# A change to a kernel

A Trainium2 kernel in Tile. Each change is traced through the code before it is run; then its result is given, and at the end why.

## The inputs

From the reference program:

~~~python
D_MODEL = 2048
BATCH = 1
SEQ = 256
DEPTH = 1
N_HEADS = 16
QK_NOPE_DIM = 128
ROPE_DIM = 64
V_HEAD_DIM = 128
Q_LORA_RANK = 512
KV_LORA_RANK = 512
MLA_WIDTH = N_HEADS * V_HEAD_DIM
CONV_WIDTH = D_MODEL
CONV_K = 3
ROPE_THETA = 10000.0
RMS_EPS = 1e-6
BLOCK_Q = 128
IN_SPLIT = [
    Q_LORA_RANK,
    KV_LORA_RANK,
    ROPE_DIM,
    MLA_WIDTH,
    CONV_WIDTH,
    CONV_WIDTH,
    CONV_WIDTH,
    CONV_WIDTH,
    D_MODEL,
    D_MODEL,
]
IN_TOTAL = sum(IN_SPLIT)
kernel_name = "hybrid_mla_shortconv_gated_merge"
_drawn_inputs = setup_inputs
def setup_inputs(seed: int = 0) -> dict:
    key = jax.random.key(seed)
    ks = jax.random.split(key, 16)
    f32 = jnp.float32
    def w(k, shape, fan_in):
        return jax.random.normal(k, shape, f32) * (fan_in ** -0.5)
    def gain(k, n):
        return 1.0 + 0.02 * jax.random.normal(k, (n,), f32)
    x = jax.random.normal(ks[0], (BATCH, SEQ, D_MODEL), f32)
    start = jax.random.randint(ks[1], (BATCH, 1), 0, 1024, dtype=jnp.int32)
    positions = start + jnp.arange(SEQ, dtype=jnp.int32)[None, :]
    return {
        "x": x,
        "positions": positions,
        "pre_norm_g": gain(ks[2], D_MODEL),
        "w_in": w(ks[3], (D_MODEL, IN_TOTAL), D_MODEL),
        "q_a_norm_g": gain(ks[4], Q_LORA_RANK),
        "w_q_b": w(ks[5], (Q_LORA_RANK, N_HEADS * (QK_NOPE_DIM + ROPE_DIM)), Q_LORA_RANK),
        "kv_a_norm_g": gain(ks[6], KV_LORA_RANK),
        "w_kv_b": w(ks[7], (KV_LORA_RANK, N_HEADS * (QK_NOPE_DIM + V_HEAD_DIM)), KV_LORA_RANK),
        "conv_w": w(ks[8], (CONV_K, CONV_WIDTH), CONV_K),
        "w_o_mla": w(ks[9], (MLA_WIDTH, D_MODEL), MLA_WIDTH),
        "w_o_conv": w(ks[10], (CONV_WIDTH, D_MODEL), CONV_WIDTH),
        "w_out": w(ks[11], (D_MODEL, D_MODEL), D_MODEL),
        "post_norm_g": gain(ks[12], D_MODEL),
    }
def setup_inputs(seed=0):
    import zlib
    import numpy as np
    out = dict(_drawn_inputs(seed))
    spreads = {}
    factors = {'q_a_norm_g': 8.0, 'kv_a_norm_g': 8.0, 'post_norm_g': 4.103}
    for name, (base, spread) in spreads.items():
        noise = np.random.default_rng([zlib.crc32(name.encode()), seed]).standard_normal(out[name].shape)
        drawn = base * np.exp(spread * noise) if base else spread * noise
        out[name] = __import__('jax').numpy.asarray(drawn.astype(out[name].dtype))
    for name, factor in factors.items():
        out[name] = (out[name] * factor).astype(out[name].dtype)
    return out
~~~

## The kernel

This version passes the check below. Parts that the changes do not touch are left out, as marked.

~~~python
import math
from contextlib import ExitStack
import numpy as np
import concourse.bass as bass
import concourse.tile as tile
from concourse import mybir
from concourse._compat import with_exitstack
from concourse.masks import make_causal_mask, make_identity
F32 = mybir.dt.float32
F32R = mybir.dt.float32r
I32 = mybir.dt.int32
AF = mybir.ActivationFunctionType
ALU = mybir.AluOpType
PSUM = bass.MemoryType.PSUM
P = 128
S = 256
NT = S // P
D = 2048
KD = D // P
H = 16
DN = 128
DR = 64
DV = 128
R = 512
KR = R // P
HG = 2
NG = H // HG
HV = 4
NV = H // HV
EPS = 1e-6
SCALE = 1.0 / math.sqrt(DN + DR)
MASKED = -3e38
UNIT = 2048
LINE = 32
HALF = UNIT // 2
SQ = S // 4
XW = S + R
PAIRS = KD // 2
FAST = (0, 3, 5, 7)
PV = {}
_at = 0
for _name, _n in (
    ("pre_g", KD), ("q_g", KR), ("kv_g", KR),
    ("freq", 1), ("sign", 1),
):
    PV[_name] = (_at, _n)
    _at += _n
PV_N = _at
def _two_pi():
    from fractions import Fraction
    return Fraction("6.28318530717958647692528676655900576839433879875021164195")
def _parts_exact(bits, n):
    from fractions import Fraction
    x = _two_pi()
    out = []
    for _ in range(n):
        e = math.frexp(float(x))[1]
        q = Fraction(2) ** (e - bits)
        c = (x / q).__floor__() * q
        out.append(float(c))
        x -= c
    return out
FINE = _parts_exact(9, 7)
COARSE = _parts_exact(16, 3)
_terms = [(2.0**29 * c, 0, c) for c in FINE] + [(2.0**14 * c, 1, c) for c in FINE]
TERMS = [(w, c) for m, w, c in sorted(_terms, reverse=True) if m > 2.0**-29]
@with_exitstack
def tile_layer(ctx: ExitStack, tc: tile.TileContext, xw, w0, xb, x, pos, pvec, post_g, wc, wz, wcv, wkr, wqk, wqr, wv, cwr, wd, wp, wo, out):
    nc = tc.nc
    def matmul(*a, **kw):
        return tc.keep_in_program_order(nc.tensor.matmul(*a, **kw))
    const = ctx.enter_context(tc.tile_pool(name="const", bufs=1))
    top = ctx.enter_context(tc.tile_pool(name="top", bufs=1, side="right"))
    ssq = top.tile([P, NT, LINE // 2], F32, name="ssq")
    part = top.tile([P, LINE], F32, name="part")[:, :NT]
    row_s = [top.tile([P, LINE], F32, name=f"fss{t}")[:, :1] for t in range(NT)]
    row_r = [top.tile([P, LINE], F32, name=f"frr{t}")[:, :1] for t in range(NT)]
    ident = top.tile([P, P], F32, name="ident")
    top.tile([P, 184 - P], F32, name="top_pad")
    wpool = ctx.enter_context(tc.tile_pool(name="wpool", bufs=1))
    psum = ctx.enter_context(tc.tile_pool(name="psum", bufs=1, space=PSUM))
    dram = ctx.enter_context(tc.tile_pool(name="dram", bufs=1, space=bass.MemoryType.DRAM))
    plan = []
    def add(ap, width=UNIT):
        plan.append((ap, width))
        return len(plan) - 1
    u_qa = [add(xw[i - 3] if i > 2 else None, 2 * XW) for i in range(KD // 2)]
    u_ckv = [add(wc[k]) for k in range(4)]
    u_kr = add(wkr, HALF)
    u_gate, u_head, u_grp = [[0] * 4 for _ in range(NV)], [[0] * 4 for _ in range(H)], {}
    made = {h: [] for h in range(H)}
    for h in range(H):
        g, second = divmod(h, HG)
        if g + 1 < NG:
            made[h].append(("a" if second else "r", g + 1))
    first = [("a", 0), ("r", 0), ("v", 0)]
    order = []
    for h in range(H):
        if h % HV == 0:
            order += [("z", 4 * (h // HV) + i) for i in range(3)]
            order += [("v", h // HV)] if h else []
            order += [("z", 4 * (h // HV) + 3)]
        order += (first if h == 0 else []) + [(h, 0), (h, 1), (h, 2)] + made[h] + [(h, 3)]
    for i, j in order:
        if i == "z":
            u_gate[j // 4][j % 4] = add(wz[j // 4, j % 4])
        elif i in ("a", "r", "v"):
            u_grp[i, j] = add({"a": wqk, "r": wqr, "v": wv}[i][j], R if i == "r" else UNIT)
        else:
            u_head[i][j] = add(wcv[i, j])
    pair_order = {(n, c): list(range(PAIRS)) for n in range(4) for c in range(2)}
    pair_order[0, 0] = [1, 2, 4, 0, 6, 3, 5, 7]
    for b in ((1, 0), (1, 1)):
        pair_order[b] = [0, 1, 3, 2, 5, 4, 7, 6]
    pair_order[2, 1] = [0, 1, 2, 4, 3, 6, 5, 7]
    pair_order[3, 0] = [0, 1, 3, 4, 2, 6, 5, 7]
    pair_order[3, 1] = [0, 1, 3, 4, 2, 6, 5, 7]
    fast = {(n, c): FAST[: {(0, 0): 2, (0, 1): 3}.get((n, c), 4)] for n in range(2) for c in range(2)}
    fast.update({(n, c): (4, 6) if n == 2 else (2, 5) for n in (2, 3) for c in range(2)})
    u_d, seven = {}, set()
    for n in range(4):
        for c in range(2):
            for k in pair_order[n, c]:
                u_d[n, c, k] = add(wd[n, c, k])
                if k in fast[n, c]:
                    seven.add(u_d[n, c, k])
    out_fast = (5, 7)
    u_pair, u_out = {}, {}
    for k in range(PAIRS):
        u_pair[k] = add(wp[k])
        if k == PAIRS // 2 - 1:
            u_out.update({(2, kk): add(wo[0, kk]) for kk in (0, 1)})
    seven.update(u_pair[k] for k in out_fast)
    u_out.update({(2, kk): add(wo[0, kk]) for kk in (2, 3)})
    u_out.update({(3, kk): add(wo[1, kk]) for kk in range(4)})
    raws, splits, early = {}, {}, {}
    done = {"raw": 0, "split": 0}
    def load_raw(i):
        ap, w = plan[i]
        t = early.get(i)
        if t is None:
            t = wpool.tile([P, UNIT], F32, name=f"raw{i}", tag="raw", bufs=3)
        if i == 0:
            pieces = [(S, XW, w0), (XW, 2 * XW, xb[0])]
        elif i in (1, 2):
            pieces = [(j * XW, (j + 1) * XW, xb[2 * i - 1 + j]) for j in range(2)]
        else:
            pieces = [(0, w, ap)]
        for a, b, piece in pieces:
            nc.sync.dma_start(out=t[:, a:b], in_=piece)
        raws[i] = t
        if i == u_qa[5]:
            tc.keep_in_program_order(nc.sync.dma_start(out=tables_pi, in_=pos))
        if i == u_ckv[1]:
            tc.keep_in_program_order(nc.sync.dma_start(out=x_tok, in_=x))
    def split_unit(i):
        t, w = raws.pop(i), plan[i][1]
        parts = []
        if i == u_kr:
            t = t[:, :w].rearrange("p (k c) -> p k c", k=KD)
            for h in range(2):
                both = wpool.tile([P, HALF], F32R, name=f"whi{i}_{h}", tag="whi", bufs=5)
                both = both[:, :].rearrange("p (k j c) -> p k j c", k=KD // 2, j=2)
                ks = slice(h * KD // 2, (h + 1) * KD // 2)
                split_act(both[:, :, 0], both[:, :, 1], t[:, ks])
                parts.append(both.rearrange("p k j c -> p k (j c)"))
            splits[i] = parts
            return
        if i <= u_qa[-1]:
            hi, lo = (wpool.tile([P, HALF], F32R, name=f"{o}{i}", tag=o, bufs=5) for o in ("whi", "wlo"))
            for j in range(2):
                k, o = 2 * i + j, j * XW
                src = x_first if k == 0 else t[:, o : o + S]
                split_scaled(x_both, src, k)
                split_act(hi[:, j * R : (j + 1) * R], lo[:, j * R : (j + 1) * R], t[:, o + S : o + XW], True)
            splits[i] = [(hi, lo)]
            return
        if i in seven:
            splits[i] = split_seven(i, t)
            return
        for h in range(0, w, HALF):
            n = min(HALF, w - h)
            if u_out[3, 0] <= i < u_out[3, 3]:
                pool = op if i == u_out[3, 0] else op_w
                hi, lo = (pool.tile([P, HALF], F32R, name=f"w{o}{i}_{h}") for o in ("hi", "lo"))
            else:
                hi = wpool.tile([P, HALF], F32R, name=f"whi{i}_{h}", tag="whi", bufs=5)
                lo = wpool.tile([P, HALF], F32R, name=f"wlo{i}_{h}", tag="wlo", bufs=5)
            split_act(hi[:, :n], lo[:, :n], t[:, h : h + n], i == u_head[0][1], i in (u_grp["r", 0], u_grp["v", 0], u_head[0][0]))
            parts.append((hi, lo))
        splits[i] = parts
    def split_seven(i, t):
        hi, lo = (wpool.tile([P, HALF], F32R, name=f"{o}{i}", tag=o, bufs=5) for o in ("whi", "wlo"))
        hi2, lo2 = part_hi(f"ph{i}"), part_lo(f"pl{i}")
        ta, tb = (sums(f"ts{i}_{j}") for j in range(2))
        ha, hb = (sums_hi(f"th{i}_{j}") for j in range(2))
        la, lb = (sums_lo(f"tl{i}_{j}") for j in range(2))
        plus = lambda o, a, b: nc.vector.tensor_tensor(o, a, b, op=ALU.add)
        two = lambda a: a.rearrange("p (j c) -> p j c", j=2)
        plus(two(ta[:, :]), two(t[:, :HALF]), t[:, 3 * R :].unsqueeze(1).to_broadcast([P, 2, R]))
        plus(tb[:, :R], ta[:, :R], t[:, R:HALF])
        plus(tb[:, R:], tb[:, :R], t[:, HALF : 3 * R])
# ... lines 203 to 205 left out
        split_act(hb[:, :], lb[:, :], tb[:, :])
        f = lambda a: (a[:, :R], a[:, R:])
        (b11, b22), (t1, t3), (t2, t4) = (list(zip(f(h), f(l))) for h, l in ((hi, lo), (ha, la), (hb, lb)))
        return {"b11": b11, "b22": b22, "b21": (hi2[:, :], lo2[:, :]), "t1": t1, "t2": t2, "t3": t3, "t4": t4}
    def ahead(i, raw=3, split=1):
        while done["raw"] < min(i + raw, len(plan)):
            load_raw(done["raw"])
            done["raw"] += 1
        while done["split"] < min(i + 1 + split, len(plan)):
            while done["raw"] <= done["split"]:
                load_raw(done["raw"])
                done["raw"] += 1
            split_unit(done["split"])
            done["split"] += 1
    def take(i):
        ahead(i)
        parts = splits.pop(i)
        if i in seven:
            return parts
        def piece(j, n):
            o = j * n
            h, o = o // HALF, o % HALF
            return parts[h][0][:, o : o + n], parts[h][1][:, o : o + n]
        return piece
    def bank(name, tag="mm", bufs=4):
        return psum.tile([P, 512], F32, name=name, tag=tag, bufs=bufs)
    def product(ps, a, b, first, last):
        (ah, al), (bh, bl) = a, b
        matmul(ps, ah, bh, start=first, stop=False)
        matmul(ps, ah, bl, start=False, stop=False)
        matmul(ps, al, bh, start=False, stop=last)
    def first_parts(blocks):
        for ps, w, both, first, _ in blocks:
            matmul(ps[:, :], w[0], both, start=first, stop=False)
    def second_parts(blocks):
        for ps, w, both, _, last in blocks:
            matmul(ps[:, :S], w[1], both[:, :S], start=False, stop=last)
    def split_act(hi, lo, src, keep=False, later=False):
        a = nc.scalar.activation(hi, src, AF.Copy)
        b = nc.vector.tensor_tensor(lo, src, hi.bitcast(F32), op=ALU.subtract)
        if keep:
            tc.keep_in_program_order(a)
        if keep or later:
            tc.keep_in_program_order(b)
    pv = const.tile([P, -(-PV_N // LINE) * LINE + S], F32, name="pv")
    nc.scalar.dma_start(out=pv[:, :], in_=pvec)
    x_first = pv[:, -(-PV_N // LINE) * LINE :]
    def col(name, k=0):
        o, _ = PV[name]
        return pv[:, o + k : o + k + 1]
    mhalf = const.tile([P, 1], F32, name="mhalf")
    nc.gpsimd.memset(mhalf[:, :], -0.5)
    hpi = const.tile([P, 1], F32, name="hpi")
    nc.gpsimd.memset(hpi[:, :], math.pi / 2)
    warm = const.tile([P, 1], F32, name="warm")
# ... lines 261 to 265 left out
    const.tile([P, LINE - 8 + 112], F32, name="const_pad")
    low = const.tile([P, HALF], F32, name="low", tag="low", bufs=1)
    cos_t, sin_t, r_x = (low[:, i * S : (i + 1) * S] for i in range(3))
    r_both = const.tile([P, LINE], F32, name="r_both")
    nc.gpsimd.memset(r_both[:, :], 0.0)
    r_col, r_sq = r_both[:, :NT], r_both[:, NT : 2 * NT]
    main = ctx.enter_context(ExitStack())
    hp = main.enter_context(tc.tile_pool(name="hp", bufs=1))
    x_both = hp.tile([P, KD, 2 * S], F32R, name="x_both")
    mix = {k: hp.tile([P, 2, 4 * P], F32R, name=f"mix{k}") for k in FAST[:2]}
    qa_parts = [hp.tile([P, 2, 2 * S], F32R, name=f"qa{i}", tag=f"qa{i}", bufs=1) for i in range(2)]
    cstack, astack = (main.enter_context(ExitStack()) for _ in range(2))
    cv_pool = cstack.enter_context(tc.tile_pool(name="cv_pool", bufs=1, side="right"))
    cv_f = cv_pool.tile([P, KD, S], F32, name="cv_f")
    at_pool = astack.enter_context(tc.tile_pool(name="at_pool", bufs=1, side="right"))
    at_f = at_pool.tile([P, H, S], F32, name="at_f")
    lstack, bstack = (main.enter_context(ExitStack()) for _ in range(2))
    lp = lstack.enter_context(tc.tile_pool(name="lp", bufs=1, side="right"))
    bp = bstack.enter_context(tc.tile_pool(name="bp", bufs=1, side="right"))
    ckv_both = bp.tile([P, KR, 2 * S], F32R, name="ckv")
    def qa(k):
        return qa_parts[k // 2][:, k % 2]
    def ckv(k):
        return ckv_both[:, k]
    kr = bp.tile([P, 2, S], F32R, name="kr")
    mask = bp.tile([P, 3 * P], F32, name="mask")
# ... lines 292 to 300 left out
    def temp(name, shape=(P, S), dt=F32, bufs=2, tag=None):
        tag, n = tag or name.rstrip("0123456789_"), shape[-1]
        if n % LINE == 0:
            return (lp if tag in ("cw", "mv1x", "mv2x") else bp).tile(list(shape), dt, name=name, tag=tag, bufs=bufs)
        return bp.tile([P, -(-n // LINE) * LINE], dt, name=name, tag=tag, bufs=bufs)[:, :n]
    def turned(src, via, n, far=None, queue=nc.gpsimd):
# ... lines 307 to 309 left out
        if far is None:
            far = dram.tile([P, P * n], F32, name="far", tag=f"far{n}", bufs=4)[:, :]
        def go():
            f = far.rearrange("(q y) (i m) -> i y q m", q=4, i=4)
            for i in range(4):
                m = via[32 * i : 32 * i + 32, :].rearrange("y (q m) -> y q m", q=4)
                tc.keep_in_program_order(queue.dma_start(out=f[i], in_=m))
        def come(dst):
            tc.keep_in_program_order(queue.dma_start(out=dst, in_=far))
        return go, come
    def by_rows(t, n):
        return t.rearrange("p (i k x) -> p k i x", i=4, k=n)
    def quarters(t):
        return t.rearrange("p k (i x) -> p k i x", i=4)
    def split_scaled(dst, src, k):
        if k < 2:
            a = nc.vector.tensor_scalar(dst[:, k, :S], src, col("pre_g", k), None, op0=ALU.mult)
        else:
            a = nc.scalar.activation(dst[:, k, :S], src, AF.Copy, scale=col("pre_g", k))
        tc.keep_in_program_order(a)
        tc.keep_in_program_order(
            nc.vector.scalar_tensor_tensor(
                dst[:, k, S:], src, col("pre_g", k), dst[:, k, :S].bitcast(F32), op0=ALU.mult, op1=ALU.subtract
            )
        )
    def squares(name, chunks):
        ss = temp(f"ss_{name}", (P, NT), tag="rms_s")
        for t, (src, junk) in enumerate(chunks):
            a = nc.scalar.activation(junk, src, AF.Square, accum_out=ss[:, t : t + 1])
            if name == "x":
                tc.keep_in_program_order(a)
        return ss
    def inverse_root(r, v):
        tc.keep_in_program_order(
            nc.gpsimd.tensor_tensor(r, v, mhalf[:, :].to_broadcast([P, NT]), op=ALU.pow)
        )
    def input_norm():
# ... lines 347 to 354 left out
        far = dram.tile([NT, S // NT], F32, name="far_r")
        rows_of = rt[:, :].rearrange("(q y) x -> y q x", q=4)
        for t in range(NT):
            tc.keep_in_program_order(
                nc.gpsimd.dma_start(out=far[t, :].rearrange("(q x) -> q x", q=4), in_=rows_of[t])
            )
        return lambda: tc.keep_in_program_order(
            nc.gpsimd.dma_start(out=r_x[:, :], in_=far[:, :].rearrange("t s -> (t s)").unsqueeze(0).to_broadcast([P, S]))
        )
    def whole(dst, ps):
        t = temp("half")
        nc.scalar.activation(t[:, :], ps[:, S:], AF.Copy)
        nc.vector.tensor_tensor(dst, ps[:, :S], t[:, :], op=ALU.add)
    def rows(dst):
        tc.keep_in_program_order(nc.vector.tensor_tensor(dst, dst, r_x[:, :], op=ALU.mult))
# ... lines 370 to 373 left out
        def scale(*a, **kw):
            tc.keep_in_program_order(nc.gpsimd.tensor_scalar(*a, **kw))
        def minus(*a):
            tc.keep_in_program_order(nc.gpsimd.tensor_tensor(*a, op=ALU.subtract))
        tc.keep_in_program_order(nc.gpsimd.tensor_copy(y[:, :], pi[:, :]))
        scale(r[:, :], y[:, :], col("freq"), None, op0=ALU.mult)
        def less(r, n, c):
            scale(y[:, :], n[:, :], c, None, op0=ALU.mult)
            minus(r[:, :], r[:, :], y[:, :])
# ... lines 383 to 411 left out
    def rope(src, dst, keep=False):
        a, b = temp("rp_a", bufs=1), temp("rp_b", bufs=1)
        first = nc.vector.tensor_tensor(a[:, :], src, cos_t[:, :], op=ALU.mult)
        if keep:
            tc.keep_in_program_order(first)
        for q in range(4):
            i, o = slice(32 * q, 32 * q + 32), slice(32 * (q ^ 1), 32 * (q ^ 1) + 32)
            nc.vector.tensor_tensor(b[o, :], src[i, :], sin_t[i, :], op=ALU.mult)
        nc.vector.tensor_tensor(dst, a[:, :], b[:, :], op=ALU.add)
    def latent_products(pss, k, w, wk):
        cols = [x_both[:, k, o : o + P] for o in (0, P, S, S + P)]
        wh, wl_ = w(wk, R)
        for i, ws, first, last in ((0, wh, True, False), (2, wh, False, False), (0, wl_, False, True)):
            for t in range(NT):
                matmul(
                    pss[t][:, :], cols[i + t], ws, start=first and k == 0, stop=last and k == KD - 1
                )
    def latent_norm(name, pss, then=None):
# ... lines 430 to 438 left out
        far = dram.tile([P, NT * R], F32, name=f"far_{name}")
        for t in range(NT):
            nc.scalar.activation(f[:, t, :], pss[t][:, :], AF.Copy, scale=r[:, t : t + 1])
            go, _ = turned(f[:, t, :], temp("cw", (P, 512), bufs=2), 4, far[:, t * R : (t + 1) * R], nc.sync)
            go()
        return lambda: tc.keep_in_program_order(
            nc.sync.dma_start(out=f, in_=far[:, :].rearrange("p (t c) -> p t c", t=NT))
        )
    def latent_split(name, both, g):
        f = lat_f[name].rearrange("p t (i k x) -> p k t i x", i=4, k=KR)
        for k in range(KR):
            hi, lo = (both(k)[:, o : o + S].rearrange("p (t i x) -> p t i x", t=NT, i=4) for o in (0, S))
            tc.keep_in_program_order(nc.scalar.activation(hi, f[:, k], AF.Copy, scale=col(g, k)))
            tc.keep_in_program_order(
                nc.vector.scalar_tensor_tensor(lo, f[:, k], col(g, k), hi.bitcast(F32), op0=ALU.mult, op1=ALU.subtract)
            )
# ... lines 455 to 474 left out
    ahead(u_kr)
    w = splits.pop(u_kr)
    ps = bank("kr")
    for k in range(KD):
# ... lines 479 to 485 left out
    def key_rope():
        rows(kr_f)
        rope(kr_f, kr_f, True)
        split_act(kr[:, 0, :], kr[:, 1, :], kr_f)
    def pair(name, shape, bufs=1):
        return [temp(f"{name}_{n}", shape, F32R, bufs, tag=f"{name}_{n}") for n in ("hi", "lo")]
# ... lines 492 to 499 left out
        def rest():
            second_parts(blocks)
            for ps in pss:
                f = temp("f")
                whole(f[:, :], ps)
                yield f
        return rest
    def group_a(g, together=False):
        w = take(u_grp["a", g])
        q = narrow([f"qn{g}_{j}" for j in range(HG)], w, 0, qa)
        keys = lambda: narrow([f"kn{g}_{j}" for j in range(HG)], w, HG, ckv)
        k = keys() if together else None
        yield
# ... lines 513 to 522 left out
    def group_r(g):
        kw = {} if g else {"tag": "cv", "bufs": 2}
        rest = narrow([f"qr{g}"], take(u_grp["r", g]), 0, qa, **kw)
        yield
        qr = temp("qr", (P, HG, S), F32R)
        (f,) = rest()
        rope(f[:, :], f[:, :])
        for j in range(HG):
            own, other = (slice(DR * i, DR * i + DR) for i in (j, 1 - j))
            split_act(qr[own, j, :], qr[other, j, :], f[own, :], g == 0)
        groups["r", g] = qr
    def group_v(v):
        vv = pair("vv", (P, NT, HV * DV))
        w = take(u_grp["v", v])
        for t in range(NT):
            ps = bank(f"vv{v}_{t}")
            for k in range(KR):
                c = [ckv(k)[:, o + t * P : o + (t + 1) * P] for o in (0, S)]
                product(ps[:, :], c, w(k, HV * DV), k == 0, k == KR - 1)
            split_act(vv[0][:, t, :], vv[1][:, t, :], ps[:, :], v == 0)
        groups["v", v] = vv
        yield
    def mixed(dst, blocks, raw):
        (a11, a21), (a12, a22) = blocks
        m7, m5, m6, m3 = (
            raw[:, j * P : (j + 1) * P].rearrange("p (i x) -> p i x", i=a11.shape[1]) if len(a11.shape) == 3 else raw[:, j * P : (j + 1) * P]
            for j in range(4)
        )
        minus = lambda o, a, b: nc.vector.tensor_tensor(o, a, b, op=ALU.subtract)
        minus(m7, a21, a11)
        minus(m5, a21, a22)
        minus(m6, a11, m5)
        minus(m3, a12, m6)
        split_act(dst[:, 0, :], dst[:, 1, :], raw)
    def mixed_x(dst, k, rows, raw):
        xs = [rows(j) for j in range(2)]
        for j, x in enumerate(xs):
            h, l = (x_both[:, 2 * k + j, o : o + S].bitcast(F32) for o in (0, S))
            nc.vector.tensor_tensor(x, h, l, op=ALU.add)
        mixed(dst, [[x[:, t * P : (t + 1) * P] for t in range(NT)] for x in xs], raw)
    def make(i, j, *more):
        return {"a": group_a, "r": group_r, "v": group_v}[i](j, *more)
    def finish_all(*steps):
        for g in steps:
            for _ in g:
                pass
    def scores(h):
# ... lines 570 to 580 left out
        for i in range(2):
            mm(o, qr[:, j, t1], kr[:, i, :], start=False, stop=i == 1)
        return lambda behind: softmax(h, sc, behind)
    def softmax(h, sc, behind):
        if h == 0:
# ... lines 586 to 611 left out
        go()
        return p, lambda: come(p[:, :])
    def turn(p):
        pt = temp("pt", (P, 2, 3 * P), F32R, 1)
        hi, lo = (pt[:, j : j + 1, :].rearrange("p o (k q) -> p (o k) q", k=3) for j in range(2))
        split_act(quarters(hi), quarters(lo), by_rows(p[:, :], 3), True)
        return pt
    def values(h, pt):
# ... lines 620 to 629 left out
        mm(both[:, :, P:], vv[0][:, 1, vs], pt[:, :, S:], start=False, stop=True)
        at = at_t[:, h // HV, :, :].rearrange("p t (i k x) -> p t i k x", i=4, k=HV)[:, :, :, j, :]
        f = temp("f")
        whole(f[:, :], o)
        nc.vector.tensor_tensor(at, f[:, :].rearrange("p (t i x) -> p t i x", t=NT, i=4), at, op=ALU.mult)
    at_t = at_f[:, :, :].rearrange("p (v t k) s -> p v t (k s)", v=NV, t=NT)
    z_ps = {}
    def quarter(pss, w, i):
        for t in range(NT):
            for k4 in range(4):
                k = 4 * i + k4
                a = [x_both[:, k, o + t * P : o + (t + 1) * P] for o in (0, S)]
                product(pss[t][:, :], a, w(k4, 512), k == 0, k == KD - 1)
    def gates(v, i):
        if i == 0:
            z_ps["now"] = [bank(f"z{v}_{t}") for t in range(NT)]
        quarter(z_ps["now"], take(u_gate[v][i]), i)
    def gates_done(v):
        for t in range(NT):
            ps, g, r = z_ps["now"][t], at_t[:, v, t, :], r_col[:, t : t + 1]
            nc.scalar.activation(g, ps[:, :], AF.Sigmoid, scale=r)
            now = nc.vector.scalar_tensor_tensor(g, ps[:, :], r, g, op0=ALU.mult, op1=ALU.mult)
            if v == 0:
                tc.keep_in_program_order(now)
    def gates_turn(v, t):
        g = at_t[:, v, t, :]
        go, come = turned(g, temp("cw", (P, 512), bufs=2), 4)
        go()
        return lambda: come(g)
    cv_t = cv_f[:, :, :].rearrange("p (j t k) s -> p j t (k s)", j=4, t=NT)
    cv_ps = {}
    def channels(h, i):
        if i == 0:
            cv_ps["now"] = [bank(f"cv{h}_{t}", tag="cv", bufs=2) for t in range(NT)]
        quarter(cv_ps["now"], take(u_head[h][i]), i)
        if i == 3:
            channels_done(*divmod(h, 4))
    def channels_done(j, n):
        for t in range(NT):
            ps, r = cv_ps["now"][t], r_col[:, t : t + 1]
            w, u = cv_w[:, t, :], cv_t[:, j, t, :]
            if n == 0:
                nc.scalar.activation(u, ps[:, :], AF.Copy, scale=r)
# ... lines 673 to 681 left out
    def channels_join(j, t):
        u, w = cv_t[:, j, t, :], cv_w[:, t, :]
        nc.vector.tensor_tensor(u, u, w, op=ALU.mult)
        via = temp("cw", (P, 512), bufs=2) if t else temp("mv2", (P, 512), bufs=1, tag="mv2x")
        go, come = turned(u, via, 4)
        go()
        return lambda: come(u)
    def taps(j, t):
        u, parts = cv_t[:, j, t, :], []
        def bring(dst, src):
            tc.keep_in_program_order(nc.gpsimd.dma_start(out=dst, in_=src))
        for d in (1, 2):
            m = temp(f"mv{d}", (P, 512), bufs=1, tag=f"mv{d}x")
            if t:
                bring(m[:d, :], cv_t[P - d :, j, 0, :])
            else:
                tc.keep_in_program_order(nc.gpsimd.memset(m[:d, :], 0.0))
            bring(m[d:, :], u[: P - d, :])
            parts.append(m[:, :])
        def tap(d):
            cw = temp("cw", (P, 512), bufs=2)
            bring(cw[:, :], cwr[2 - d : 3 - d, 512 * j : 512 * (j + 1)].to_broadcast([P, 512]))
            return cw
        def join(dst, a, b, op):
            tc.keep_in_program_order(nc.vector.tensor_tensor(dst, a, b, op=op))
        cws = [tap(d) for d in (1, 2)]
        yield
        for a, cw in zip(parts, cws):
            join(a, a, cw[:, :], ALU.mult)
        join(parts[0], parts[0], parts[1], ALU.add)
# ... lines 712 to 716 left out
    cv_w = bp.tile([P, NT, 512], F32, name="cv_w")
    tap, coming, ps_by_head = None, [], {}
    def arrive():
        coming.pop(0)()
    def score(h, later=False):
        made_here = scores(h)
        def rest():
            ps_by_head[h], come = made_here(later)
            coming.append(come)
        return rest if later else rest()
    for h in range(H):
        v, at = divmod(h, HV)
        if at == 0:
            for i in range(4):
                gates(v, i)
                if v == 0 and i == 0:
                    ckv_come()
                elif v == 0 and i == 1:
                    next(table_parts)
                    key_rope()
                elif v == 0 and i == 2:
                    latent_split("qa", qa, "q_g")
                elif v and i == 0:
                    arrive()
                elif v and i == 1:
                    pt = turn(ps_by_head.pop(h - 1))
                    next(tap)
                elif v and i == 2:
                    o = values(h - 1, pt)
                    next(o)
# ... lines 747 to 763 left out
        if h == 0:
            score(h)
        if at in (1, 3) and h < H - 1:
            arrive()
        if at == 0:
# ... lines 769 to 773 left out
        else:
            pt = turn(ps_by_head.pop(h - 1))
        if h == H - 2:
            score(h + 1)
        if h == 3 * HV + 1:
            mix[FAST[2]] = const.tile([P, 2, 4 * P], F32R, name=f"mix{FAST[2]}", tag="low", bufs=1)
        if v and at == 1:
            k = FAST[v - 1]
            mixed_x(mix[k], k, lambda j: temp("f")[:, :], temp("cw", (P, 512), bufs=2)[:, :])
        if h == H - 2:
            k = FAST[3]
            mix[k] = hp.tile([P, 2, 4 * P], F32R, name=f"mix{k}", tag="qa0", bufs=1)
            mixed_x(mix[k], k, lambda j: temp("f")[:, :], temp("cg", (P, 512), bufs=1)[:, :])
        if at == 2 or h == H - 1:
            next(tap)
# ... lines 789 to 796 left out
        if not at:
            arrive()
            if v:
                coming.append(channels_join(v - 1, 0))
        ahead_by_one = at in (0, 2) and h < H - 2
        if ahead_by_one:
            rest = score(h + 1, later=True)
        finish_all(*steps[::-1])
        if h == H - 1:
            pt = turn(ps_by_head.pop(h))
        channels(h, 3)
        if ahead_by_one:
            rest()
        if at == 2 or h == H - 1:
            next(tap)
        while len(coming) > ahead_by_one and h < H - 1:
            arrive()
        if h == H - 1:
# ... lines 815 to 817 left out
        if at == 1:
            tap = taps(v, 1)
            next(tap)
        elif at == 3 and h + 1 < H or h == H - 2:
            tap = taps(v, 0)
            next(tap)
    coming.append(channels_join(3, 0))
    while coming:
        arrive()
    bstack.close()
    spool = ctx.enter_context(ExitStack())
    sp = spool.enter_context(tc.tile_pool(name="sp", bufs=1))
    def ring(tag, dt, size=HALF, bufs=2):
        return lambda name: sp.tile([P, size], dt, name=name, tag=tag, bufs=bufs)
    sums, sums_hi, sums_lo = (ring(tag, dt) for tag, dt in (("ts", F32), ("th", F32R), ("tl", F32R)))
    for r in (sums, sums_hi):
        r("home")
    gate = [[None] * NT for _ in range(2)]
    def gate_tile(n, t):
        gate[n][t] = sp.tile([P, D], F32, name=f"g{n}_{t}")
# ... lines 838 to 843 left out
    def at_place(k):
        return x_both, k
    cv_first, cv_stack = {}, main.enter_context(ExitStack())
    def cv_place(k):
        return (cv_first["area"], k) if k < 8 else (x_both, k - 8)
    def m_place(k):
        return x_both, (k + 8) % KD
    def part_of(place):
        def part(k, t):
            area, k = place(k)
            return tuple(area[:, k, o + t * P : o + (t + 1) * P] for o in (0, S))
        return part
    x_part, cv_part, m_part = part_of(at_place), part_of(cv_place), part_of(m_place)
    def split_turned(src, place, c, t):
        area, k = place(4 * c)
        hi, lo = (area[:, k : k + 4, o + t * P : o + (t + 1) * P] for o in (0, S))
        split_act(quarters(hi), quarters(lo), by_rows(src, 4), True)
    def split_group(place, src, c):
        for t in range(NT):
            split_turned(src[:, c, t, :], place, c, t)
    def mixed_turned(dst, src, k):
        c, k = divmod(k, 2)
        rows = [by_rows(src(c, t), 4) for t in range(NT)]
        mixed(dst, [[x[:, 2 * k + j] for x in rows] for j in range(2)], const.tile([P, HALF], F32, name=f"xm{c}{k}", tag="low", bufs=1)[:, : 4 * P])
    def columns(c, j):
        return slice((2 * c + j) * R, (2 * c + j + 1) * R)
    def block(n, c, part, mix, between, outs=None):
        small = [("st", 1), ("o", 1), ("cv", 2), ("cv", 2)]
        homes = {False: [("mm", 4)] * 4, True: small}
        sums_at = n < 2 or c == 1
        q = {}
        for at, names in ((not sums_at, ("p2", "q3", "q4", "d22")), (sums_at, ("p1", "q5", "q7", "q6"))):
            for name, (tag, bufs) in zip(names, homes[at]):
                q[name] = bank(f"{name}_{n}{c}", tag=tag, bufs=bufs)
        order, quick = pair_order[n, c], fast[n, c]
        mix_part = lambda k, j: tuple(mix[k][:, o, j * P : (j + 1) * P] for o in range(2))
        calls = []
        for k in order:
            if k in quick:
                for name, a, b in (
                    ("p1", part(2 * k, 0), "b11"), ("q5", mix_part(k, 1), "t1"), ("q7", mix_part(k, 0), "t3"),
                    ("q6", mix_part(k, 2), "t2"), ("p2", part(2 * k + 1, 0), "b21"), ("q3", mix_part(k, 3), "b22"),
                    ("q4", part(2 * k + 1, 1), "t4"),
                ):
                    calls.append((k, name, a, b))
            else:
                for name, t, j in (("p2", 0, 0), ("q3", 0, 1), ("q4", 1, 0), ("d22", 1, 1)):
                    for i in range(2):
                        calls.append((k, name, part(2 * k + i, t), {(0, 0): 0, (1, 1): 1, (1, 0): 2, (0, 1): 3}[i, j]))
        firsts, lasts = {}, {}
        for at, (k, name, a, b) in enumerate(calls):
            firsts.setdefault(name, at)
            lasts[name] = at
        tt = lambda o, a, b, op=ALU.add: nc.vector.tensor_tensor(o, a, b, op=op)
        def first_sums(outs):
            ev = hp.tile([P, 2 * R], F32, name=f"ev_{n}{c}", tag="qa1", bufs=1)
            t_a, t_b = ev[:, :R], ev[:, R:]
            if outs is None:
                more = const.tile([P, HALF], F32, name=f"more_{n}{c}", tag="low", bufs=1)
                outs = [[t_a, t_b], [more[:, :R], more[:, R:]]]
            (o11, o12), (o21, o22) = outs
            nc.scalar.activation(t_a, q["p1"][:, :], AF.Copy)
            tt(t_b, q["q6"][:, :], t_a, ALU.subtract)
            tt(o21, q["q7"][:, :], t_b)
            tt(o12, q["q5"][:, :], t_b)
            tt(o22, q["q5"][:, :], o21)
            return outs, t_a
        at = 0
        for i, k in enumerate(order):
            w = take(u_d[n, c, k])
            if i == max(order.index(f) for f in quick) + 1:
                outs, t_a = first_sums(outs)
                (o11, o12), (o21, o22) = outs
            between(i)
            while at < len(calls) and calls[at][0] == k:
                _, name, a, b = calls[at]
                product(q[name][:, :], a, w[b] if k in quick else w(b, R), firsts[name] == at, lasts[name] == at)
                at += 1
        tt(o11, q["p2"][:, :], t_a)
        tt(o12, q["q3"][:, :], o12)
        tt(o21, q["q4"][:, :], o21, ALU.subtract)
        tt(o22, q["d22"][:, :], o22)
        return outs
    def features(c):
        for t in range(NT):
            split_turned(gate[0][t][:, c * R : (c + 1) * R], m_place, c, t)
    make_identity(nc, ident[:, :])
    for n in range(2):
        if n:
            lstack.close()
            last_gate = spool.enter_context(tc.tile_pool(name="last_gate", bufs=1))
            gate[1][1] = last_gate.tile([P, D], F32, name="g1_1")
        for c in range(2):
            def between(i):
                if n == c == 1 and i in (2, 4, 6):
                    split_group(at_place, at_t, i // 2 - 1)
            outs = [[gate[n][t][:, columns(c, j)] for j in range(2)] for t in range(NT)]
            block(n, c, x_part, mix, between, outs)
            for t in range(NT):
                for o in outs[t]:
                    nc.scalar.activation(o, o, AF.Sigmoid, scale=r_col[:, t : t + 1])
    def between(c, i):
        if c == 0 and i in (1, 2):
            if i == 1:
                split_group(at_place, at_t, 3)
            mixed_turned(mix_at[fast[2, 0][i - 1]], lambda c, t: at_t[:, c, t, :], fast[2, 0][i - 1])
        elif (c, i) == (0, 3):
            astack.close()
            cv_first["area"] = cv_stack.enter_context(tc.tile_pool(name="cv_first", bufs=1, side="right")).tile(
                [P, KD // 2, 2 * S], F32R, name="cv_first"
            )
        if (c, i) in ((0, 4), (0, 6), (1, 3), (1, 5)):
            split_group(cv_place, cv_t, {(0, 4): 0, (0, 6): 1, (1, 3): 2, (1, 5): 3}[c, i])
    quarters_of = [(t, j) for t in range(NT) for j in range(2)]
    mix_at = dict(zip(fast[2, 1], (mix[k] for k in FAST)))
    for c in range(2):
        q = block(2, c, x_part, mix_at, lambda i: between(c, i))
        for t, j in quarters_of:
            g = gate[0][t][:, columns(c, j)]
            nc.vector.tensor_tensor(g, q[t][j], g, op=ALU.mult)
    def between(c, i):
        if c == 0 and i in (1, 2):
            mixed_turned(mix_cv[fast[3, 0][i - 1]], lambda c, t: cv_t[:, c, t, :], fast[3, 0][i - 1])
        elif c and i in (4, 5):
            features(i - 4)
    mix_cv = dict(zip(fast[3, 0], (mix[k] for k in FAST)))
    for c in range(2):
        q = block(3, c, cv_part, mix_cv, lambda i: between(c, i))
        steps = []
        for t, j in quarters_of:
            m, y = (gate[i][t][:, columns(c, j)] for i in range(2))
            nc.vector.tensor_tensor(y, q[t][j], y, op=ALU.mult)
            nc.vector.tensor_tensor(m, m, y, op=ALU.add)
            steps.append((turned(m, y, 4), m))
            steps[-1][0][0]()
        for (_, come), m in steps:
            come(m)
    def out_product(ps, t, w, kk):
        for k4 in range(4):
            k = 4 * kk + k4
            product(ps[:, :], m_part(k, t), w(k4, 512), k == 0, k == KD - 1)
    def out_products(pss, w, kk):
        for t in range(NT):
            out_product(pss[t], t, w, kk)
    pair_banks = {
        tj: bank(f"pair{tj[0]}{tj[1]}", tag=tag, bufs=2 if tag == "cv" else 1)
        for tj, tag in zip(quarters_of, ("st", "o", "cv", "cv"))
    }
    block_of = {(0, 0): 0, (1, 1): 1, (1, 0): 2, (0, 1): 3}
    def pair_products(k):
        w = take(u_pair[k])
        for (t, j), ps in pair_banks.items():
            for i in range(2):
                product(ps[:, :], m_part(2 * k + i, t), w(block_of[i, j], R), k == i == 0, t == j == i == 1 and k == PAIRS - 2)
    mix_m = dict(zip(out_fast, (mix[k] for k in FAST)))
    def pair_by_seven(k, name, home):
        w = take(u_pair[k])
        part = lambda j: tuple(mix_m[k][:, o, j * P : (j + 1) * P] for o in range(2))
        last = k == out_fast[-1]
        ev, more = home
        t_a, t_b, o21, o22 = (e[:, o : o + R] for e in (ev, more) for o in (0, R))
        p1, q6 = (bank(f"{n}_{name}") for n in ("p1", "q6"))
        product(p1[:, :], m_part(2 * k, 0), w["b11"], True, True)
        product(q6[:, :], part(2), w["t2"], True, True)
        nc.scalar.activation(t_a, p1[:, :], AF.Copy)
        nc.vector.tensor_tensor(t_b, q6[:, :], t_a, op=ALU.subtract)
        product(pair_banks[0, 0][:, :], m_part(2 * k + 1, 0), w["b21"], False, last)
        product(pair_banks[0, 1][:, :], part(3), w["b22"], False, last)
        product(pair_banks[1, 0][:, :], m_part(2 * k + 1, 1), w["t4"], False, last)
        q5, q7 = (bank(f"{n}_{name}") for n in ("q5", "q7"))
        product(q5[:, :], part(1), w["t1"], True, True)
        product(q7[:, :], part(0), w["t3"], True, True)
        nc.vector.tensor_tensor(o21, q7[:, :], t_b, op=ALU.add)
        nc.vector.tensor_tensor(t_b, q5[:, :], t_b, op=ALU.add)
        nc.vector.tensor_tensor(o22, q5[:, :], o21, op=ALU.add)
    for k in range(PAIRS // 2):
        pair_products(k)
    pss = {2: [bank(f"out2_{t}") for t in range(NT)]}
    for kk in (0, 1):
        w = take(u_out[2, kk])
        if kk:
            for j in (2, 3):
                features(j)
                k = out_fast[j - 2]
                mixed_turned(mix_m[k], lambda c, t: gate[0][t][:, c * R : (c + 1) * R], k)
        out_products(pss[2], w, kk)
    held = [
        hp.tile([P, HALF], F32, name="ev_out", tag="qa1", bufs=1),
        const.tile([P, HALF], F32, name="more_out", tag="low", bufs=1),
    ]
    for k in range(PAIRS // 2, PAIRS):
        if k == out_fast[0]:
            pair_by_seven(k, "a", held)
        elif k in out_fast:
            home = [sums(f"held{i}") for i in range(2)]
            pair_by_seven(k, "b", home)
            for a, b in zip(held, home):
                nc.vector.tensor_tensor(a[:, :], a[:, :], b[:, :], op=ALU.add)
        else:
            pair_products(k)
    pair_out = dict(zip(quarters_of, (e[:, o : o + R] for e in held for o in (0, R))))
    for tj, o in pair_out.items():
        nc.vector.tensor_tensor(o, pair_banks[tj][:, :], o, op=ALU.subtract if tj == (1, 0) else ALU.add)
    spool.close()
    cv_stack.close()
    cstack.close()
    op_w = ctx.enter_context(tc.tile_pool(name="op_w", bufs=1, side="right"))
    op = ctx.enter_context(tc.tile_pool(name="op", bufs=1))
    xr = op.tile([P, NT, D], F32, name="xr")
    og = op.tile([P, NT, D], F32, name="og")
    gb = op.tile([P, D], F32, name="gb")
    nc.scalar.dma_start(out=gb[:, :], in_=post_g.to_broadcast([P, D]))
    nc.scalar.dma_start(out=xr[:, :, :], in_=x)
    def out_block(c, t, ps):
        cs = slice(512 * c, 512 * c + 512)
        junk = op.tile([P, 512], F32, name=f"junk{c}_{t}", tag="junk", bufs=2)
        nc.scalar.activation(junk[:, :], ps[:, :], AF.Square, accum_out=ssq[:, t, c : c + 1])
        if c == 3 and t:
            return ps
        og_now = nc.vector.tensor_tensor(og[:, t, cs], ps[:, :], gb[:, cs], op=ALU.mult)
        if c == 3:
            tc.keep_in_program_order(og_now)
    last = []
    def row_norm(t):
        ss, rr = row_s[t], row_r[t]
        nc.scalar.activation(ss[:, :], ssq[:, t, 3:4], AF.Sqrt, scale=1.0 / D, bias=part[:, t : t + 1])
        tc.keep_in_program_order(nc.vector.reciprocal(rr[:, :], ss[:, :]))
        return rr
    def normed(t, a, b, rr):
        cs = slice(a, b)
        r = nc.vector.scalar_tensor_tensor(
            og[:, t, cs], og[:, t, cs], rr[:, 0:1], xr[:, t, cs], op0=ALU.mult, op1=ALU.add
        )
        tc.keep_in_program_order(r)
    def store(t, a, b, src):
        tc.keep_in_program_order(nc.sync.dma_start(out=out[t * P : (t + 1) * P, a:b], in_=src))
    def finish(t):
        rr = row_norm(t)
        for a, b in ((0, 256), (256, 512), (512, 1024), (1024, 1536), (1536, 2048)):
            normed(t, a, b, rr)
            store(t, a, b, og[:, t, a:b])
    def finish_by_two(t, ps):
        fins = [bank(f"fin{i}", tag=tag, bufs=2 if tag == "cv" else 1)[:, :S] for i, tag in enumerate(("st", "o", "cv"))]
        cuts = [(512 + S * i, 512 + S * (i + 1)) for i in range(3)]
        for fin, (a, b) in zip(fins, cuts):
            matmul(fin, ident[:, :], xr[:, t, a:b], start=True, stop=False)
        def weighted(a, b):
            r = nc.vector.tensor_tensor(og[:, t, 1536 + a : 1536 + b], ps[:, a:b], gb[:, 1536 + a : 1536 + b], op=ALU.mult)
            tc.keep_in_program_order(r)
        weighted(0, 256)
        rr = row_norm(t)
        dg = op.tile([P, P], F32, name="dg")
        tc.keep_in_program_order(nc.scalar.activation(dg[:, :], ident[:, :], AF.Copy, scale=rr[:, 0:1]))
        o = op.tile([P, 768], F32, name="o_fin")
        for i, (fin, (a, b)) in enumerate(zip(fins, cuts)):
            matmul(fin, dg[:, :], og[:, t, a:b], start=False, stop=True)
            tc.keep_in_program_order(nc.scalar.activation(o[:, S * i : S * (i + 1)], fin, AF.Copy))
        normed(t, 0, 512, rr)
        store(t, 0, 512, og[:, t, :512])
        normed(t, 1280, 1536, rr)
        weighted(256, 512)
        store(t, 512, 1024, o[:, :512])
        normed(t, 1536, 2048, rr)
        store(t, 1280, 2048, og[:, t, 1280:])
        store(t, 1024, 1280, o[:, 512:])
    for kk in (2, 3):
        out_products(pss[2], take(u_out[2, kk]), kk)
    for (t, c), o in pair_out.items():
        out_block(c, t, o)
    for t in range(NT):
        out_block(2, t, pss[2][t])
    nc.vector.reduce_sum(part[:, :], ssq[:, :, :3], axis=mybir.AxisListType.X)
    nc.vector.tensor_scalar(part[:, :], part[:, :], 1.0 / D, EPS, op0=ALU.mult, op1=ALU.add)
    pss = [bank(f"out3_{t}") for t in range(NT)]
    for t in range(NT):
        for kk in range(4):
            if t == 0:
                last.append(take(u_out[3, kk]))
            out_product(pss[t], t, last[kk], kk)
        ps = out_block(3, t, pss[t])
        finish_by_two(t, ps) if t else finish(t)
def _cols(w):
    k, n = w.shape
    return np.ascontiguousarray(
        w.reshape(k // P, P, n // P, P).transpose(2, 1, 0, 3)
    ).reshape(n // P, P, k)
def _feat(v):
    return v.reshape(-1, P).T
def kernel(x, positions, pre_norm_g, w_in, q_a_norm_g, w_q_b, kv_a_norm_g, w_kv_b,
           conv_w, w_o_mla, w_o_conv, w_out, post_norm_g):
    import concourse.bacc as bacc
    from concourse.bass_utils import run_bass_kernel_spmd
    arr = lambda a: np.asarray(a)
    x, w_in, w_q_b, w_kv_b = arr(x), arr(w_in), arr(w_q_b), arr(w_kv_b)
    conv_w, w_o_mla, w_o_conv, w_out = arr(conv_w), arr(w_o_mla), arr(w_o_conv), arr(w_out)
# ... lines 1139 to 1141 left out
    q_a, c_kv, k_r, z, c_in, b_g, c_g, z_c, g_m, g_c = (
        w_in[:, a:b] for a, b in zip(cuts[:-1], cuts[1:])
    )
    wq = w_q_b.reshape(R, H, DN + DR)
    wkv = w_kv_b.reshape(R, H, DN + DV)
    def grouped(w):
        w = _cols(np.ascontiguousarray(w).reshape(R, -1)).reshape(NG, -1, P, R)
        return np.ascontiguousarray(w.transpose(0, 2, 1, 3)).reshape(NG, P, -1)
# ... lines 1150 to 1152 left out
    def in_pairs(w):
        q = w.reshape(PAIRS, 2, P, 2, 2, R).transpose(3, 0, 2, 1, 4, 5)
        return np.stack([q[..., i, j, :] for i, j in ((0, 0), (1, 1), (1, 0), (0, 1))], axis=-2).reshape(2, PAIRS, P, UNIT)
    freq = (10000.0 ** (-np.arange(0, DR, 2) / DR)).astype(np.float32)
    pv = np.zeros((P, PV_N), np.float32)
    cols = {
        "pre_g": _feat(arr(pre_norm_g)), "q_g": _feat(arr(q_a_norm_g)), "kv_g": _feat(arr(kv_a_norm_g)),
        "freq": np.tile(freq, 4)[:, None],
# ... lines 1161 to 1166 left out
    arrays = {
# ... lines 1168 to 1172 left out
        "pvec": np.concatenate([pv, np.zeros((P, -PV_N % LINE), np.float32), xt[0]], axis=1),
        "post_g": arr(post_norm_g).reshape(1, D),
        "wc": c_kv.reshape(4, 4, P, R).transpose(0, 2, 1, 3).reshape(4, P, UNIT),
        "wz": z.reshape(4, 4, P, 4, 512).transpose(3, 0, 2, 1, 4).reshape(4, 4, P, UNIT),
# ... lines 1177 to 1191 left out
    for name, a in arrays.items():
        ins[f"{name}_dram"] = a
        args.append(
            nc.dram_tensor(f"{name}_dram", a.shape, mybir.dt.from_np(a.dtype), kind="ExternalInput").ap()
        )
    args.append(nc.dram_tensor("out_dram", (S, D), F32, kind="ExternalOutput").ap())
# ... lines 1198 to 1202 left out
~~~

## The check

Each version is built for the chip and then run in the instruction-level simulator with its race detector on. The run must end, and the outputs must be finite and agree with the reference within bounds. A version can fail by a data race, a semaphore race, a deadlock, NaN or inf, wrong values, a read of memory that it has not written, or a refusal by the build. The simulator fills memory that was never written with NaN and refuses most reads of bytes that still belong to an earlier tile. Tile gives a tile its slot at its first write; tiles of one tag take their slots in the order in which the code first writes them, while other ready work may be reordered; a deadlock over slots is found when the kernel is built. The race detector takes semaphore waits and drains, with what follows from them, as order. Queue order serves between TensorE's matmuls and transposes, except in the row-tile case below; on another engine it does not order a compute instruction's write after an earlier compute instruction's read, whatever the distance. It also counts as data races, when nothing orders them, two engines on one PSUM bank and 32-partition quadrant, reads included; two matmuls from different row tiles of one tiling mode into one bank and quadrant; and two Pool instructions in which different Q7 cores both read or both write the same 16 partitions, the cores being counted from each operand's start partition. A wait on an engine's compute instruction covers its earlier compute instructions. Most reads of SBUF or PSUM bytes last written under another tensor's name are refused, padding included.

## Change 1, to the kernel above

~~~diff
--- before.py
+++ after.py
@@ -112,11 +112,10 @@
     pair_order[0, 0] = [1, 2, 4, 0, 6, 3, 5, 7]
     for b in ((1, 0), (1, 1)):
         pair_order[b] = [0, 1, 3, 2, 5, 4, 7, 6]
-    pair_order[2, 1] = [0, 1, 2, 4, 3, 6, 5, 7]
     pair_order[3, 0] = [0, 1, 3, 4, 2, 6, 5, 7]
     pair_order[3, 1] = [0, 1, 3, 4, 2, 6, 5, 7]
     fast = {(n, c): FAST[: {(0, 0): 2, (0, 1): 3}.get((n, c), 4)] for n in range(2) for c in range(2)}
-    fast.update({(n, c): (4, 6) if n == 2 else (2, 5) for n in (2, 3) for c in range(2)})
+    fast.update({(2, 0): (4, 6), (2, 1): (4, 6, 2), (3, 0): (2, 5), (3, 1): (2, 5)})
     u_d, seven = {}, set()
     for n in range(4):
         for c in range(2):
~~~

### Trace

1. Diff, line by line.
   - `pair_order[2, 1]` is deleted, so block (2, 1) falls back to `list(range(PAIRS))`, i.e. [0,1,2,3,4,5,6,7]. This sets the order of `add(wd[2, 1, k])`, `take` and `calls`.
   - `fast[2, 1]` goes from (4, 6) to (4, 6, 2); the other three entries for n = 2, 3 keep their values. This touches `seven`, the plan, the split rings, the banks p1/q5/q6/q7, and `mix_at = dict(zip(fast[2, 1], (mix[k] for k in FAST)))`.

2. Plan and weights. `u_d[2,1,k]` is added in the same `pair_order` that `block` walks, so `take` meets units in plan order. `seven.add` marks 2, 4 and 6 of this block. `split_seven` returns b11, b22, b21 and t1 to t4, all the names the quick branch uses. No key is missing. Closed by `if k in fast[n, c]: seven.add(...)`.

3. Does the later last quick index disturb the sums? `max(order.index(f) for f in quick) + 1` was 5 + 1 = 6; with the new order, index of 6 is 6, so `first_sums` runs at i = 7, still within 0..7. The calls for p1, q5, q7 and q6 are k = 2, 4, 6; `firsts` is at k = 2 and `lasts` at k = 6, so each group is closed before i = 7. p2, q3, q4 and d22 start at k = 0 and end at k = 7. The banks for p1.. are st, o, cv, cv as before (`sums_at` true for c = 1). This closes.

4. The mixed operand. FAST = (0, 3, 5, 7). Before: `mix_at` = {4: mix[0], 6: mix[3]}. After: {4: mix[0], 6: mix[3], 2: mix[5]}. The quick branch for k = 2 reads `mix_part(2, 0..3)`, hence all of mix[5]. Who writes mix_at[2]? In `between(c, i)` for n = 2 the only writer is `mixed_turned(mix_at[fast[2, 0][i - 1]], ...)` with `fast[2, 0]` = (4, 6): i = 1 fills mix_at[4], i = 2 fills mix_at[6]. Nothing fills mix_at[2]. Its last writer is `mixed_x(mix[k], k, ...)` with k = FAST[2] = 5, so the contents would be mixtures of x at pair 5, not of the attention rows at pair 2. Finite, but wrong, if the run gets there.

5. Does the tile still hold its slot there? mix[5] is made by `const.tile([P, 2, 4 * P], F32R, ..., tag="low", bufs=1)`. The same one-slot tag serves `xm{c}{k}` in `mixed_turned` and `more_{n}{c}` in `first_sums`. In block (2, 0) the code at i = 1 makes the xm tile for k = 4 and `mixed` writes it through `minus(m7, ...)`. That first write needs the "low" slot, and hence the release of mix[5], which depends on all accessors of mix[5].
   Before the change, those ended with the reads at k = 5 in blocks (1, 0) and (1, 1), where `outs` is given and no `more` tile is made. So the slot was free by then.

6. After the change, accessors of mix[5] include the matmuls q5, q7, q6, q3 of block (2, 1) at k = 2. Following the chain:
   - xm for k = 4 waits for those matmuls.
   - `split_act(dst[:, 0, :], dst[:, 1, :], raw)` fills mix_at[4] = mix[0] from that xm tile.
   - block (2, 0) at k = 4 reads mix_at[4] in its q5, q7, q6 and q3 products.
   - Every matmul goes through `tc.keep_in_program_order(nc.tensor.matmul(...))`, so block (2, 1)'s k = 2 matmuls come after block (2, 0)'s k = 4 ones.
   The chain returns to its start. The slot cannot be given, whatever other ready work moves.

7. Can another slot break the ring? The tag has `bufs=1` at every use, and `const` stays open for the whole kernel, so no pool close frees it. `more_20`, later in block (2, 0), waits for the same slot and adds a second ring: the reads that free that block's q5 and q7 banks write it, and block (2, 1)'s p2, q3, q4 and d22 need those banks at k = 0, before its k = 2 matmuls. No exit.

8. Remaining place: block 3. `mix_cv` zips `fast[3, 0]` = (2, 5) with mix[0] and mix[3]; unchanged. `mix_m` uses (5, 7) with the same two. Neither reaches mix[5].

9. Weighing. Two faults stand: mix[5] is never filled with attention mixtures (wrong values), and its "low" slot is demanded by xm before its new last readers can run (a slot cycle). The cycle is certain on every schedule and is met at the build, before any value is computed. The forecast is a deadlock over the "low" slot found when the kernel is built.

Verdict before the run: it deadlocks (chance of passing: 2 in 100).

### Result

The version deadlocked.

~~~text
DeadlockException: Deadlock detected!
Tile xm20_7001 (needed by I-7002, InstTensorTensor from kernel.py::550) is waiting for a slot of tag 'low' of pool 'const' (bufs=1); all of that tag's slots are held by mix5_4982.
Tile th151_0_7168 (needed by I-7179, InstActivation from kernel.py::243) is waiting for a slot of tag 'th' of pool 'sp' (bufs=2); all of that tag's slots are held by th149_0_7081, th149_1_7082.
Tile whi152_1024_7213 (needed by I-7215, InstActivation from kernel.py::243) is waiting for a slot of tag 'whi' of pool 'wpool' (bufs=5); all of that tag's slots are held by whi149_7075, whi150_0_7127, whi150_1024_7131, whi151_7162, whi152_0_7209.
Tile raw155_7299 (needed by I-7300, InstDMACopy from kernel.py::149) is waiting for a slot of tag 'raw' of pool 'wpool' (bufs=3); all of that tag's slots are held by raw152_7160, raw153_7207, raw154_7242.
If the tiles on a line above must be live at the same time, raise bufs= for their tag or give some of them another tag.
  line 1197, in kernel: with tile.TileContext(nc, schedule_with_timeline_sim=True) as tc:
~~~

## Trying a fix

Steps 4 to 6 found this fault: xm20_7001 waits for the one slot of tag 'low' held by mix5_4982, whose new readers come later. A repair needs another tile for pair 2 and must fill it; mix[7], in tag "qa0", is idle after block (1, 1).

~~~diff
--- before.py
+++ after.py
@@ -943,9 +943,9 @@
                     nc.scalar.activation(o, o, AF.Sigmoid, scale=r_col[:, t : t + 1])
     def between(c, i):
-        if c == 0 and i in (1, 2):
+        if c == 0 and i in (1, 2, 3):
             if i == 1:
                 split_group(at_place, at_t, 3)
-            mixed_turned(mix_at[fast[2, 0][i - 1]], lambda c, t: at_t[:, c, t, :], fast[2, 0][i - 1])
-        elif (c, i) == (0, 3):
+            mixed_turned(mix_at[fast[2, 1][i - 1]], lambda c, t: at_t[:, c, t, :], fast[2, 1][i - 1])
+        if (c, i) == (0, 3):
             astack.close()
             cv_first["area"] = cv_stack.enter_context(tc.tile_pool(name="cv_first", bufs=1, side="right")).tile(
@@ -955,5 +955,5 @@
             split_group(cv_place, cv_t, {(0, 4): 0, (0, 6): 1, (1, 3): 2, (1, 5): 3}[c, i])
     quarters_of = [(t, j) for t in range(NT) for j in range(2)]
-    mix_at = dict(zip(fast[2, 1], (mix[k] for k in FAST)))
+    mix_at = dict(zip(fast[2, 1], (mix[k] for k in (0, 3, 7))))
     for c in range(2):
         q = block(2, c, x_part, mix_at, lambda i: between(c, i))
~~~

mix[5] keeps no reader past block (1, 1), so xm20 gets "low". Pair 2 is mixed into mix[7] at i = 3, before astack.close(), from at_t that is still whole; more_20 follows in that slot. No tile is added, so space is unchanged. The new risks are the tighter split rings, with quick units 2, 4 and 6, and rounding from one more combined pair. The x blocks already use four such pairs, so both look small. Chance of passing: 85 in 100.

The patched version passed the check.

The run confirms that the build gets through and that values stay within bounds with three combined pairs in block (2, 1); no chip ran it. The patch cures the fault. "No tile is added" is false: `xm10` is a new scratch tile, in the old slot. Only blocks (1, 0) and (1, 1) use four pairs. Given up is some room for overlap: `cv_first` must wait for pair 2's reads of `at_f`.

## Why change 1 failed

The rule that decides the case is that a slot is freed only after all accessors of its tile; it comes from Tile's slot handling. Before the change `zip(fast[2, 1], ...)` stopped after two operands, so the third entry of `FAST` was not reached, and the last matmuls on `mix[5]` stood before the first scratch tile of block (2, 0). The other three waits are likely the weight stream backing up behind the ring.

On a chip. The build stops while the instructions are being ordered, so no program exists and nothing reaches a chip.

The trace in hindsight. Steps 5 and 6 decided it, and they hold: the message shows the slot wait that they traced. Step 4's missing fill did not show in the failing run, which stopped at the build. The patched version mends both faults together, so its pass shows that values are within bounds with the fill in place, but does not measure what leaving it out would have done.

To carry over. When a change gives a tile a later reader, check whether another tile of its tag that needs that slot must be written first to feed work that the reader waits for, by its data or by kept program order. When a list of selected pairs grows, check also that the code that fills their operands grows with it.
